# A change to a kernel

A Trainium2 kernel in Tile for eight cores. Each change is traced through the code before it is run; then its result is given, and at the end why.

## The inputs

From the reference program:

~~~python
D_MODEL = 1024
BATCH = 1
SEQ = 512
DEPTH = 2
N_META = 16
BLOCK_Q = 128
MIX_WIDTH = D_MODEL // 2
V_HEAD_DIM = 64
MLA_HEADS = MIX_WIDTH // V_HEAD_DIM
QK_NOPE_DIM = 64
QK_ROPE_DIM = 32
QK_HEAD_DIM = QK_NOPE_DIM + QK_ROPE_DIM
Q_LORA_RANK = 3 * D_MODEL // 8
KV_LORA_RANK = D_MODEL // 4
ROPE_BASE = 10000.0
CONV_WIDTH = MIX_WIDTH
CONV_K = 3
S5_WIDTH = MIX_WIDTH
S5_GROUP = 16
S5_GROUPS = S5_WIDTH // S5_GROUP
S5_STATE = 64
N_BRANCH = 3
D_FF = 128 * ((8 * D_MODEL // 3 + 127) // 128)
ALPHA = (2.0 * DEPTH) ** 0.25
BETA = (8.0 * DEPTH) ** -0.25
LN_EPS = 1e-5
RMS_EPS = 1e-6
IN_SPLITS = (Q_LORA_RANK, KV_LORA_RANK, QK_ROPE_DIM, CONV_WIDTH, CONV_WIDTH, CONV_WIDTH, S5_WIDTH, N_BRANCH * D_MODEL)
D_IN = sum(IN_SPLITS)
kernel_name = "hybrid_mla_shortconv_s5_deepnorm_macaron"
~~~

The reference program's inputs, by name, type and shape, before any split over the cores:

~~~text
x: bfloat16 [1, 512, 1024]
meta: bfloat16 [16, 1024]
ffn1_w_gate: bfloat16 [2, 1024, 2816]
ffn1_w_up: bfloat16 [2, 1024, 2816]
ffn1_w_down: bfloat16 [2, 2816, 1024]
ln1_g: bfloat16 [2, 1024]
ln1_b: bfloat16 [2, 1024]
w_in: bfloat16 [2, 1024, 5792]
mla_q_norm_g: bfloat16 [2, 384]
mla_w_uq: bfloat16 [2, 384, 768]
mla_kv_norm_g: bfloat16 [2, 256]
mla_w_ukv: bfloat16 [2, 256, 1024]
mla_w_o: bfloat16 [2, 512, 1024]
conv_w: bfloat16 [2, 3, 512]
conv_b: bfloat16 [2, 512]
conv_w_out: bfloat16 [2, 512, 1024]
s5_a_re: bfloat16 [2, 32, 64]
s5_a_im: bfloat16 [2, 32, 64]
s5_log_dt: bfloat16 [2, 32]
s5_b_re: bfloat16 [2, 32, 64, 16]
s5_b_im: bfloat16 [2, 32, 64, 16]
s5_c_re: bfloat16 [2, 32, 16, 64]
s5_c_im: bfloat16 [2, 32, 16, 64]
s5_d: bfloat16 [2, 32, 16]
s5_w_glu: bfloat16 [2, 512, 512]
s5_b_glu: bfloat16 [2, 512]
s5_w_out: bfloat16 [2, 512, 1024]
w_o: bfloat16 [2, 1024, 1024]
ln2_g: bfloat16 [2, 1024]
ln2_b: bfloat16 [2, 1024]
ffn2_w_gate: bfloat16 [2, 1024, 2816]
ffn2_w_up: bfloat16 [2, 1024, 2816]
ffn2_w_down: bfloat16 [2, 2816, 1024]
ln3_g: bfloat16 [2, 1024]
ln3_b: bfloat16 [2, 1024]
~~~

## The kernel

This version passes the check below. Parts that the changes do not touch are left out, as marked.

~~~python
import math
import numpy as np
import ml_dtypes
from concourse import mybir
import concourse.bass as bass
G = [list(range(8))]
ACT = mybir.ActivationFunctionType
OP = mybir.AluOpType
BF = mybir.dt.bfloat16
F32 = mybir.dt.float32
I32 = mybir.dt.int32
T, H, S, NT, F = 528, 264, 8, 33, 8
QB = 88
ALPHA = math.sqrt(2.0)
PI = math.pi
TURN = 6.283185
MAGIC = 1.5 * 2.0 ** 23
def input_shard_spec():
    a = ("core_a", "core_b", "hbm")
    col = (None, None, a)
    row = (None, a, None)
# ... lines 22 to 32 left out
def _consts():
    pos = np.arange(T, dtype=np.float32)
# ... lines 35 to 63 left out
def kernel(tc, ins, outs):
    nc = tc.nc
    V, A, P, PE, SP = nc.vector, nc.scalar, nc.gpsimd, nc.tensor, nc.sync
    from contextlib import ExitStack
    es = ExitStack()
    with es:
        cp = es.enter_context(tc.sbuf_pool(name="cp", bufs=1))
        wp = es.enter_context(tc.sbuf_pool(name="wp", bufs=1))
        ffp = es.enter_context(tc.sbuf_pool(name="ffp", bufs=2))
        xp = es.enter_context(tc.sbuf_pool(name="xp", bufs=2))
        sp = es.enter_context(tc.sbuf_pool(name="sp", bufs=2))
        pp = es.enter_context(tc.psum_pool(name="pp", bufs=3))
        ps1 = es.enter_context(tc.psum_pool(name="ps1", bufs=2))
        def pair():
# ... lines 78 to 85 stand in the diff
        cst = cp.tile([128, 128 + QB + 2], BF, name="cst")
        sel, mask, selr = cst[:, 0:128], cst[:, 128:128 + QB], cst[:, 128 + QB:130 + QB]
# ... lines 88 to 104 stand in the diff
        W = [dict(), dict()]
        def load_ffn(l, nm):
            wg = ffp.tile([128, 8, 352], BF, name="wg", tag="wg")
            wu = ffp.tile([128, 8, 352], BF, name="wu", tag="wu")
            wd = ffp.tile([128, 3, 1024], BF, name="wd", tag="wd")
            SP.dma_start(out=wg[:], in_=ins[nm + "_w_gate"][l].rearrange("(k p) c -> p k c", p=128))
            SP.dma_start(out=wu[:], in_=ins[nm + "_w_up"][l].rearrange("(k p) c -> p k c", p=128))
            W[l][nm] = (wg, wu, wd)
        def load_down(l, nm):
            wd = W[l][nm][2]
            d = ins[nm + "_w_down"][l]
            SP.dma_start(out=wd[:, 0:2, :], in_=d[0:256].rearrange("(k p) c -> p k c", p=128))
            SP.dma_start(out=wd[0:96, 2, :], in_=d[256:352])
        def load_win(l):
            w = wp.tile([128, 8, 768], BF, name="win", tag="win")
            src = ins["w_in"][l].rearrange("(k p) c -> p k c", p=128)
            P.memset(w[:, :, 80:96], 0.0)
            SP.dma_start(out=w[:, :, 0:48], in_=src[:, :, bass.ds(pid * 48, 48)])
            SP.dma_start(out=w[:, :, 48:80], in_=src[:, :, bass.ds(pid * 32 + 384, 32)])
            SP.dma_start(out=w[:, :, 96:128], in_=src[:, :, 640:672])
# ... lines 125 to 131 left out
        def load_mix(l):
# ... lines 133 to 136 left out
            glu = wp.tile([128, 4, 128], BF, name="glu", tag="glu")
            wo = wp.tile([128, 1024], BF, name="wo", tag="wo")
            def rows(dst, name, k):
                src = ins[name][l].rearrange("(r k j) c -> k r j c", r=8, k=k)
                for i in range(k):
                    SP.dma_start(out=dst[:, i], in_=src[i])
            rows(uq[:, :, 0:96], "mla_w_uq", 3)
            rows(wkv[:], "mla_w_ukv", 2)
            P.tensor_scalar(uq[:, :, 96:112], uq[:, :, 80:96], -1.0, 0.0, OP.mult, OP.add)
            P.tensor_copy(uq[:, :, 112:128], uq[:, :, 64:80])
            P.memset(glu[:, :, 0:64], 0.0)
            rows(glu[:, :, 64:128], "s5_w_glu", 4)
            for i, nm in enumerate(("mla_w_o", "conv_w_out", "s5_w_out")):
                rows(wout[:, i], nm, 4)
            SP.dma_start(out=wo[:], in_=ins["w_o"][l])
            d["uq"], d["wkv"] = uq, wkv
            d["out"], d["glu"], d["wo"] = wout, glu, wo
        lnraw = cp.tile([96, 128], BF, name="lnraw")
        prm = cp.tile([128, 3, 4], BF, name="prm")
        braw = cp.tile([128, 2, 4, 16], BF, name="braw")
# ... lines 157 to 184 stand in the diff
        SP.dma_start(out=tqd[:], in_=nc.inline_tensor(k_f32, name="kf32")[:, :])
        load_mix(0)
        load_ffn(0, "ffn2")
        load_down(0, "ffn2")
        load_ffn(1, "ffn1")
        load_down(1, "ffn1")
        load_win(1)
# ... lines 192 to 198 stand in the diff
            ps = single((128, 8, 128), BF)
# ... lines 200 to 206 stand in the diff
            xo = xp.tile([128, 8, NT], F32, name="xr%d" % h, tag="xr%d" % h)
            V.tensor_copy(xo[:], xg[h][1][:, :, bass.ds(pidv * NT, NT)])
            xown[h] = xo
        ones = cp.tile([128, 128], BF, name="ones")
        P.memset(ones[:], 1.0 / 1024)
        lnp = cp.tile([128, 6, 2, 8], F32, name="lnp")
        def prep_ln():
            ps = single((128, 1024), BF)
            PE.transpose(ps[:, 0:96], lnraw[:, :], ident[0:96, 0:96])
            V.tensor_copy(lnp[:].rearrange("p a l f -> p (a l f)"), ps[:, 0:96])
        smf = cp.tile([128, 2, 8], F32, name="smf")
        tabC = cp.tile([128, 4, T], BF, name="tabC")
        tabS = cp.tile([128, 4, T], BF, name="tabS")
        mag = cp.tile([128, 4], F32, name="mag")
        BT = cp.tile([128, 8, 128], BF, name="BT")
        CT = cp.tile([128, 8, 128], BF, name="CT")
# ... lines 223 to 247 stand in the diff
            V.tensor_sub(sc[:], sc[:], nn[:])
            A.activation(sc[:], sc[:], ACT.Sin, scale=TURN)
            nr, ni, den, t1, t2 = t4("nr"), t4("ni"), t4("den"), t4("t1"), t4("t2")
            cr, ci = t4("cr"), t4("ci")
            V.tensor_mul(nr[:], mag[:], sc[:, 0])
            V.tensor_scalar(nr[:], nr[:], -1.0, None, OP.add)
            V.tensor_mul(ni[:], mag[:], sc[:, 1])
# ... lines 255 to 260 left out
            V.tensor_add(t1[:], t1[:], t2[:])
            V.tensor_mul(cr[:], t1[:], den[:])
            V.tensor_mul(t1[:], ni[:], are)
# ... lines 264 to 274 stand in the diff
            V.tensor_mul(b2[:], braw[:, 1], cib)
            V.tensor_sub(bb[:, 0].rearrange("p l t h -> p (l t) h"), b1[:], b2[:])
            V.tensor_mul(b1[:], braw[:, 1], crb)
            V.tensor_mul(b2[:], braw[:, 0], cib)
            V.tensor_add(bb[:, 1].rearrange("p l t h -> p (l t) h"), b1[:], b2[:])
            for c in range(2):
                for t in range(2):
                    for g in range(2):
# ... lines 283 to 293 stand in the diff
                        V.tensor_scalar(Y[64:128, :, t, c, g * 64:g * 64 + 64], craw[64:128, :, c],
# ... lines 295 to 352 stand in the diff
            def rhs(self, f):
                return xg[self.h][1][:, f]
            def out(self, ap):
                return ap
        class XG:
            def __init__(self, t):
                self.t = t
            def rhs(self, f):
                return self.t[:, :, f * NT:f * NT + NT]
# ... lines 362 to 365 left out
        def evac_rows(h, mm, scale):
            for j in range(4):
                ps = pair()
                for i in range(2):
                    mm(2 * j + i, ps[:, i, 0:H])
                o = m8[h][:].rearrange("p s (f t) -> p f s t", f=8)[:, 2 * j:2 * j + 2]
                src = ps[:, :, 0:H].rearrange("p f (s t) -> p f s t", s=8)
                for i in range(2):
                    if j % 2:
# ... lines 375 to 380 stand in the diff
            hs = sp.tile([128, 3, H], BF, name="hs", tag="hs")
            for m in range(3):
                n = 128 if m < 2 else 96
                ps = pair()
                for i, w in enumerate((wg, wu)):
                    for f in range(8):
                        PE.matmul(x.out(ps[0:n, i, 0:H]), w[:, f, m * 128:m * 128 + n], x.rhs(f),
                                  start=f == 0, stop=f == 7)
                t = sp.tile([128, H], F32, name="ft", tag="ft")
# ... lines 390 to 401 stand in the diff
            y = yi[0:p].bitcast(F32)
            V.tensor_scalar(yi[0:p], v.bitcast(I32), 1, None, OP.logical_shift_right)
            V.tensor_scalar(yi[0:p], yi[0:p], -1.0, 1597463007.0, OP.mult, OP.add)
            t = sp.tile([128, n], F32, name="rt" + tag, tag="rt" + tag)
            V.tensor_mul(t[0:p], y, v)
            V.tensor_mul(t[0:p], t[0:p], y)
            V.scalar_tensor_tensor(t[0:p], t[0:p], -10.0 / 3.0, t[0:p], OP.add, OP.mult)
            V.scalar_tensor_tensor(y, t[0:p], 5.0, y, OP.add, OP.mult)
            return y
        def layer_norm(l, i, h, last=False):
            pz = single()
            for r in range(8):
                PE.matmul(pz[:, 0:H], ident, rv[h][:, r], start=r == 0, stop=r == 7)
            z = sp.tile([128, 8, NT], F32, name="lnz", tag="lnz")
            V.scalar_tensor_tensor(z[:].rearrange("p f t -> p (f t)"), xown[h][:].rearrange("p f t -> p (f t)"),
                                   ALPHA, pz[:, 0:H], OP.mult, OP.add)
# ... lines 418 to 423 stand in the diff
            ms = sp.tile([128, NT], F32, name="lnm", tag="lnm")
            A.activation(ms[:], ps[:, 0:NT], ACT.Square)
            mb = ps[:, 0:NT].unsqueeze(1).broadcast_to([128, 8, NT])
            V.tensor_sub(z[:], z[:], mb)
            vr = sp.tile([128, NT], F32, name="lnv", tag="lnv")
            V.scalar_tensor_tensor(vr[:], ps[:, NT:2 * NT], 1e-5, ms[:], OP.add, OP.subtract)
            vr = rsqrt(vr[:], NT, 128, "ln")
            V.scalar_tensor_tensor(z[:], z[:], 0.375, vr.unsqueeze(1).broadcast_to([128, 8, NT]), OP.mult, OP.mult)
            xf = xp.tile([128, 8, NT], F32, name="xr%d" % h, tag="xr%d" % h)
            for f in range(8):
                g, b = lnp[:, 2 * i, l, f:f + 1], lnp[:, 2 * i + 1, l, f:f + 1]
                if f % 2:
                    A.activation(xf[:, f], z[:, f], ACT.Identity, scale=g, bias=b)
                else:
                    V.tensor_scalar(xf[:, f], z[:, f], g, b, OP.mult, OP.add)
            xo = sp.tile([128, 8, NT], BF, name="xo", tag="xo")
            V.tensor_copy(xo[:], xf[:])
            xown[h] = xf
            if last:
                ps = single((128, 8, 128), BF)
                for f in range(8):
# ... lines 445 to 451 stand in the diff
            if i == 0:
                xl = sp.tile([128, 8, NT], BF, name="xl", tag="xl")
                V.tensor_sub(xl[:], xf[:], xo[:])
                low = xg[h][(l * 3 + i + 1) % 2]
                gather(low[:], xl[:].rearrange("p f t -> p (f t)"), "R p f -> S p R f")
# ... lines 457 to 464 left out
        def proj_a(l, h):
            d = L[h]
            ps = single()
            proj_tile(l, h, 0, ps[:, 0:H], fine=True)
            kc = d["kc"] = kcs[h]
            hs = slice(H * h, H * h + H)
            V.tensor_mul(kc[0:32], ps[96:128, 0:H], tkc[:, hs])
            V.tensor_mul(kc[32:64], ps[96:128, 0:H], tqd[96:128, hs])
            sq = sp.tile([128, H], BF, name="csq", tag="csq")
            A.activation(sq[0:80], ps[0:80, 0:H], ACT.Square)
            PE.matmul(ps[:, 0:H], sel[0:80], sq[0:80], start=False, stop=True, skip_group_check=True)
            cs = sp.tile([128, H], BF, name="cs", tag="cs")
            A.activation(cs[0:96], ps[0:96, 0:H], ACT.Copy, scale=smf[0:96, l, 6:7])
            gather(cg[h][:], cs[0:96], "R (k j) t -> S (R j) k t", k=6, j=16)
        def proj_b(l, h):
            d = L[h]
            ps = pair()
            proj_tile(l, h, 128, ps[:, 0, 0:H], fine=True)
            bu = sp.tile([128, H], BF, name="bu%d" % h, tag="bu%d" % h, bufs=1)
            A.copy(bu[64:128], ps[64:128, 0, 0:H])
            b32 = sp.tile([64, H], F32, name="b32", tag="b32")
            A.copy(b32[:], ps[0:64, 0, 0:H])
            d["bu"] = bu
            proj_tile(l, h, 256, ps[:, 1, 0:H], fine=True)
            xb = sp.tile([128, H], F32, name="xb", tag="xb")
            A.copy(xb[64:128], ps[0:64, 1, 0:H])
            uc = ucs[l]
# ... lines 492 to 497 stand in the diff
                for c in range(2):
                    PE.matmul(ps[:, c, 0:H], BT[64:128, (l * 2 + t) * 2 + c, :], bu[64:128], start=True, stop=True)
                A.copy(bs[:, t], ps[:, :, 0:H])
            hs = slice(H * h, H * h + H)
            cb = tabC[:, 2 * l:2 * l + 2, hs].unsqueeze(2).broadcast_to([128, 2, 2, H])
            sb_ = tabS[:, 2 * l:2 * l + 2, hs].unsqueeze(2).broadcast_to([128, 2, 2, H])
            d["cb"], d["sb"] = cb, sb_
            pr = sp.tile([128, 2, 2, H], BF, name="pr", tag="pr", bufs=1)
            qr = sp.tile([128, 2, 2, H], BF, name="qr", tag="qr", bufs=1)
            for t in range(2):
                V.tensor_mul(pr[:, t], bs[:, t], cb[:, t])
                V.tensor_mul(qr[:, t], bs[:, t], sb_[:, t])
            V.tensor_add(bs[:, :, 0], pr[:, :, 0], qr[:, :, 1])
            V.tensor_sub(bs[:, :, 1], pr[:, :, 1], qr[:, :, 0])
            z = sp.tile([128, 2, 2, H], BF, name="z%d" % h, tag="z%d" % h, bufs=1)
            zp = L[0].get("z") if h else None
            for t in range(2):
                for c in range(2):
                    V.tensor_tensor_scan(z[:, t, c], mag[:, 2 * l + t:2 * l + t + 1].broadcast_to([128, H]),
                                         bs[:, t, c],
                                         zp[:, t, c, H - 1:H] if h else 0.0, OP.mult, OP.add)
            d["z"] = z
            e2 = sp.tile([128, H], BF, name="e2", tag="e2")
            d["e2"] = e2
            y = sp.tile([64, H], F32, name="cy", tag="cy")
            o = H * h
            V.tensor_scalar(y[:], uc[:, o:o + H], smf[0:64, l, 0:1], smf[0:64, l, 3:4], OP.mult, OP.add)
            V.scalar_tensor_tensor(y[:], uc[:, o + 1:o + 1 + H], smf[0:64, l, 1:2], y[:], OP.mult, OP.add)
            V.scalar_tensor_tensor(y[:], uc[:, o + 2:o + 2 + H], smf[0:64, l, 2:3], y[:], OP.mult, OP.add)
            V.tensor_mul(e2[0:64], y[:], b32[:])
        def proj_c(l, h):
            d = L[h]
            gt = sp.tile([128, 3, H], F32, name="gt%d" % h, tag="gt%d" % h, bufs=1)
            for i in range(3):
# ... lines 532 to 538 stand in the diff
            pr = sp.tile([128, 2, 2, H], BF, name="pr2", tag="pr", bufs=1)
            qr = sp.tile([128, 2, 2, H], BF, name="qr2", tag="qr", bufs=1)
            for t in range(2):
                V.tensor_mul(pr[:, t], z[:, t], d["cb"][:, t])
                V.tensor_mul(qr[:, t], z[:, t], d["sb"][:, t])
            ps = single()
            y = ps[:, 0:H]
            PE.matmul(y, Dm[64:128, l], d["bu"][64:128], start=True, stop=False)
            for t in range(2):
                i = (l * 2 + t) * 2
                PE.matmul(y, CT[:, i], pr[:, t, 0], start=False, stop=False)
                PE.matmul(y, CT[:, i + 1], pr[:, t, 1], start=False, stop=False)
                PE.matmul(y, CTn[:, i // 2], qr[:, t, 1], start=False, stop=False)
                PE.matmul(y, CT[:, i + 1], qr[:, t, 0], start=False, stop=t == 1)
            r = slice(64, 128)
            sq = sp.tile([128, H], F32, name="gsq", tag="gsq", bufs=1)
            A.activation(sq[r], ps[r, 0:H], ACT.Square)
            V.tensor_scalar(sq[r], sq[r], 0.044715, 1.0, OP.mult, OP.add)
            V.tensor_mul(sq[r], sq[r], ps[r, 0:H])
            th = sp.tile([128, H], BF, name="gth", tag="gth")
            A.activation(th[r], sq[r], ACT.Tanh, scale=math.sqrt(2 / PI))
            V.scalar_tensor_tensor(d["e2"][r], th[r], 1.0, ps[r, 0:H], OP.add, OP.mult)
            gather(e2g[h], d["e2"][:], "R (k j) t -> S (R j) k t", k=8, j=16)
        def glu(l, h):
            d = L[h]
            ps = single()
            for k in range(4):
                PE.matmul(ps[:, 0:H], W[l]["glu"][:, k], e2g[h][:, 4 + k], start=k == 0, stop=k == 3)
            r = slice(64, 128)
            th = sp.tile([128, H], BF, name="uth", tag="gth")
            A.activation(th[r], ps[r, 0:H], ACT.Tanh, scale=0.25, bias=bgl[r, l:l + 1])
            e3 = sp.tile([128, H], BF, name="e3", tag="e3")
            V.scalar_tensor_tensor(e3[r], th[r], 1.0, d["e2"][r], OP.add, OP.mult)
            gather(e3g[h], e3[r], "R (k j) t -> S (R j) k t", k=4, j=16)
        def attn(l, h):
            d = L[h]
            c = cg[h]
# ... lines 576 to 580 left out
            v6 = sp.tile([128, 6], F32, name="v6", tag="v6")
            sv = st[0:QB, 0:6].rearrange("p (b a) -> p a b", a=2)
            V.tensor_scalar(v6[0:QB, 0:3], sv[:, 1], 1.0 / 256, 1e-6, OP.mult, OP.add)
            V.tensor_scalar(v6[0:QB, 3:6], sv[:, 0], 1.0 / 384, 1e-6, OP.mult, OP.add)
            rs = rsqrt(v6[0:QB], 6, QB, "at")
            V.tensor_scalar(rs[:, 3:6], rs[:, 3:6], 0.375 * 96 ** -0.5, None, OP.mult)
# ... lines 587 to 590 left out
                              start=k == 0, stop=k == 1)
            kt = kts[h]
# ... lines 593 to 598 stand in the diff
                PE.matmul(ps[:, b * QB:b * QB + QB], kt[0:QB, b], identf[0:QB, 0:QB], start=False, stop=b == 2)
            kl = kls[l]
# ... lines 601 to 605 left out
            qf = sp.tile([128, H], F32, name="qf", tag="qf", bufs=1)
            V.tensor_mul(qf[:], ps[:, 0:H], tq[:, hs])
            qh = sp.tile([128, H], BF, name="qh", tag="qh")
            A.copy(qh[:], qf[:])
# ... lines 610 to 615 stand in the diff
                s = pair()
                sf = s[:].rearrange("p a b -> p (a b)")
                qs = qh[:, qb * QB:qb * QB + QB]
                lo = min(nk - QB, 512)
                segs = [(0, nk - QB), (nk - QB, nk)]
                base = nk - QB
                doff = base if nk <= 512 else 512
                qsl = ql[:, qb * QB:qb * QB + QB]
                for a, b in ((qs, kh), (qs, kl), (qsl, kh)):
                    if base:
                        PE.matmul(sf[0:QB, 0:base], a, b[:, 0:base], start=a is qs and b is kh,
                                  stop=a is qsl, skip_group_check=True)
                    PE.matmul(sf[0:QB, doff:doff + QB], a, b[:, base:nk],
# ... lines 629 to 635 stand in the diff
                    V.tensor_scalar(mx[0:QB, 1:2], mx[0:QB, 0:1], rq, -1.0, OP.mult, OP.mult)
                    A.activation(pt[0:QB, 0:nk], sf[0:QB, 0:nk], ACT.Exp, bias=mx[0:QB, 1:2], scale=rq,
                                 accum_out=mx[0:QB, 2:3])
                else:
                    V.reduce_max(mx[0:QB, 0:1], sf[0:QB, 0:base], axis=mybir.AxisListType.X)
                    V.reduce_max(mx[0:QB, 1:2], sf[0:QB, doff:doff + QB], axis=mybir.AxisListType.X)
                    V.tensor_scalar(mx[0:QB, 1:2], mx[0:QB, 0:1], mx[0:QB, 1:2], -1.0, OP.max, OP.mult)
                    V.tensor_mul(mx[0:QB, 1:2], mx[0:QB, 1:2], rq)
                    A.activation(pt[0:QB, 0:base], sf[0:QB, 0:base], ACT.Exp, bias=mx[0:QB, 1:2], scale=rq,
                                 accum_out=mx[0:QB, 2:3])
                    A.activation(pt[0:QB, base:nk], sf[0:QB, doff:doff + QB], ACT.Exp, bias=mx[0:QB, 1:2], scale=rq,
                                 accum_out=mx[0:QB, 3:4])
# ... lines 648 to 653 stand in the diff
                pT = sp.tile([128, 6 * QB], BF, name="pT", tag="pT")
                (A.copy if qb % 2 else V.tensor_copy)(pT[0:QB, 0:nk], tp[0:QB, 0:nk])
                op = single()
# ... lines 657 to 662 stand in the diff
            wout = W[l]["out"]
            acc = []
            for i, src in ((1, e2g[h]), (0, e4g[h]), (2, e3g[h])):
                ps = single()
                for k in range(4):
                    PE.matmul(ps[:, 0:H], wout[:, i, k], src[:, k], start=k == 0, stop=k == 3)
                m = sp.tile([128, H], F32, name="mm", tag="mm", bufs=3)
                V.scalar_tensor_tensor(m[:], d["gt"][:, i], 1.0, ps[:, 0:H], OP.add, OP.mult)
                acc.append(m)
# ... lines 672 to 680 stand in the diff
            ucs.append(cp.tile([64, T + 2], F32, name="uc%d" % l))
            khs.append(cp.tile([128, T], BF, name="kh%d" % l))
            kls.append(cp.tile([128, T], BF, name="kl%d" % l))
            v = cp.tile([128, 6, 128], BF, name="vh%d" % l)
            P.memset(v[:, :, 64:128], 0.0)
            vhs.append(v)
        kcs, kts = [], []
        for h in range(2):
            k = cp.tile([128, H], F32, name="kc%d" % h)
            P.memset(k[64:128], 0.0)
            kcs.append(k)
# ... lines 692 to 723 stand in the diff
            for a in range(2):
                cs = slice(a * 512, a * 512 + 512)
                src = fin[h][a * NT:a * NT + NT]
                if h:
                    SP.dma_start(out=o[248:512, cs].rearrange("(r t) c -> t r c", r=8), in_=src)
# ... lines 729 to 734 stand in the diff
~~~

## The check

Each version is built for the chip and then run in the instruction-level simulator with its race detector on. The run must end, and the outputs must be finite and agree with the reference within bounds. A version can fail by a data race, a semaphore race, a deadlock, NaN or inf, wrong values, a read of memory that it has not written, or a refusal by the build. The simulator fills memory that was never written with NaN and refuses most reads of bytes that still belong to an earlier tile. Tile gives a tile its slot at its first write; tiles of one tag take their slots in the order in which the code first writes them, while other ready work may be reordered; a deadlock over slots is found when the kernel is built.

## Change 1, to the kernel above

~~~diff
--- before.py
+++ after.py
@@ -78,8 +78,6 @@
             return pp.tile([128, 2, 512], F32, name="pair", tag="pair")
         def single(shape=(128, 512), dt=F32):
             return ps1.tile(list(shape), dt, name="single", tag="single")
-        early_cm = tc.sbuf_pool(name="s5p", bufs=1)
-        early = early_cm.__enter__()
         k_id, k_cst, k_f32, k_tk = _consts()
         ident = cp.tile([128, 128], BF, name="ident")[:]
         SP.dma_start(out=ident, in_=nc.inline_tensor(k_id, name="kident")[:, :])
@@ -88,17 +86,49 @@
         tqd = cp.tile([128, T + 256], F32, name="tqd")
         tq, dup, identf = tqd[:, 0:T], tqd[:, T:T + 128], tqd[:, T + 128:T + 256]
         tkc = cp.tile([32, T], F32, name="tkc")
+        m8 = [cp.tile([128, 8, H], BF, name="m8%d" % h) for h in range(2)]
+        xg = [[cp.tile([128, 8, H], BF, name="xg%d%d" % (h, i)) for i in range(2)] for h in range(2)]
+        rv = [cp.tile([128, 8, H], BF, name="rv%d" % h) for h in range(2)]
+        cg = [cp.tile([128, 6, H], BF, name="cg%d" % h) for h in range(2)]
+        eb = [cp.tile([128, 16, H], BF, name="eb%d" % h) for h in range(2)]
+        e2g = [eb[h][:, 0:8] for h in range(2)]
+        e3g = [eb[h][:, 8:12] for h in range(2)]
+        e4g = [eb[h][:, 12:16] for h in range(2)]
+        fin = [eb[h][0:2 * NT].rearrange("p s f -> p (s f)")[:, 0:4096].rearrange("p (s f) -> p s f", s=8)
+               for h in range(2)]
+        flat = lambda lst: [t[:] for row in lst for t in (row if isinstance(row, list) else [row])]
+        cc = es.enter_context(tc.collective(
+            replica_groups=G, sems=44,
+            shared_outs=flat([xg[0], xg[1], rv, cg, eb])))
+        nsem = [0]
+        def nxt():
+            nsem[0] += 1
+            return cc.sems[nsem[0] - 1]
+        def reduce_scatter(h, i):
+            s = nxt()
+            inc = cc.remote_dma_broadcast_einops(rv[h][:], m8[h][:], remote_sem=s,
+                                                 rearrange="R p S f -> S p R f")
+            cc.wait_inc(s, inc, acquire=[rv[h][:]])
+        def gather(dst, src, pat, **sizes):
+            s = nxt()
+            inc = cc.remote_dma_broadcast_einops(dst, src, remote_sem=s, repeat=pat, sizes=sizes or None)
+            cc.wait_inc(s, inc, acquire=[dst])
+        def tmp2(tag):
+            t = sp.tile([128, 2, 2, H], BF, name="t" + tag, tag=tag, bufs=1)
+            return t[:].rearrange("p a b t -> p (a b t)")
+        def tmp3(tag):
+            t = sp.tile([128, 3, H], F32, name="t" + tag, tag=tag, bufs=1)
+            return t[:].rearrange("p a t -> p (a t)").bitcast(BF)[:, 0:1024]
         blocks = [(0, 16, None), (16, 128, 0), (144, 120, 128),
                   (264, 128, 248), (392, 128, 376), (520, 8, 504)]
-        m8 = [cp.tile([128, 8, H], BF, name="m8%d" % h) for h in range(2)]
         mv = [m[:].rearrange("p s f -> p (s f)") for m in m8]
-        xr = [early.tile([16, 1024], BF, name="xr0"), mv[0][:, 0:1024],
-              early.tile([128, 1024], BF, name="xr2"), mv[1][:, 0:1024], mv[1][:, 1024:2048], mv[0][:, 1024:2048]]
+        xr = [tmp3("gt0"), mv[0][:, 0:1024],
+              tmp3("gt1"), mv[1][:, 0:1024], mv[1][:, 1024:2048], mv[0][:, 1024:2048]]
         def load_block(i):
             t0, n, r = blocks[i]
             src = ins["meta"][:, :] if r is None else ins["x"][0, r:r + n, :]
             SP.dma_start(out=xr[i][0:n, :], in_=src)
-        for i in range(3):
+        for i in (1, 0, 2):
             load_block(i)
         pid = SP.partition_id()
         pidv = V.partition_id()
@@ -157,28 +187,28 @@
         craw = cp.tile([128, 2, 2, 64], BF, name="craw")
         sm = cp.tile([128, 2, 8], BF, name="sm")
         P.memset(sm[:], 1.0)
-        A.dma_start(out=prm[:, 0, :], in_=ins["s5_a_re"].rearrange("l (t g) n -> (g n) l t", g=2))
-        A.dma_start(out=prm[:, 1, :], in_=ins["s5_a_im"].rearrange("l (t g) n -> (g n) l t", g=2))
+        P.dma_start(out=prm[:, 0, :], in_=ins["s5_a_re"].rearrange("l (t g) n -> (g n) l t", g=2))
+        P.dma_start(out=prm[:, 1, :], in_=ins["s5_a_im"].rearrange("l (t g) n -> (g n) l t", g=2))
         for g in range(2):
-            A.dma_start(out=prm[g * 64:g * 64 + 64, 2, :],
+            P.dma_start(out=prm[g * 64:g * 64 + 64, 2, :],
                         in_=ins["s5_log_dt"].rearrange("l (t g) -> g l t", g=2)[g].partition_broadcast(64))
-        A.dma_start(out=braw[:, 0], in_=ins["s5_b_re"].rearrange("l (t g) n h -> (g n) l t h", g=2))
-        A.dma_start(out=braw[:, 1], in_=ins["s5_b_im"].rearrange("l (t g) n h -> (g n) l t h", g=2))
+        P.dma_start(out=braw[:, 0], in_=ins["s5_b_re"].rearrange("l (t g) n h -> (g n) l t h", g=2))
+        P.dma_start(out=braw[:, 1], in_=ins["s5_b_im"].rearrange("l (t g) n h -> (g n) l t h", g=2))
         load_ffn(0, "ffn1")
         for c, nm in enumerate(("s5_c_re", "s5_c_im")):
-            A.dma_start(out=craw[64:128, :, c, :], in_=ins[nm].rearrange("l g h n -> (g h) l n"))
+            P.dma_start(out=craw[64:128, :, c, :], in_=ins[nm].rearrange("l g h n -> (g h) l n"))
         for i, nm in enumerate(("ln1_g", "ln1_b", "ln2_g", "ln2_b", "ln3_g", "ln3_b")):
-            A.dma_start(out=lnraw[16 * i:16 * i + 16, :], in_=ins[nm].rearrange("l (f p) -> (l f) p", p=128))
+            P.dma_start(out=lnraw[16 * i:16 * i + 16, :], in_=ins[nm].rearrange("l (f p) -> (l f) p", p=128))
         load_down(0, "ffn1")
         for i in range(3, 6):
             load_block(i)
         cw = cp.tile([64, 6], BF, name="cw")
-        A.dma_start(out=cw[:], in_=ins["conv_w"].rearrange("l k c -> c (l k)"))
-        A.dma_start(out=sm[0:64, :, 3:4], in_=ins["conv_b"].rearrange("l c -> c l").unsqueeze(2))
-        A.dma_start(out=sm[64:128, :, 4:5], in_=ins["s5_b_glu"].rearrange("l c -> c l").unsqueeze(2))
-        A.dma_start(out=sm[64:128, :, 5:6], in_=ins["s5_d"].rearrange("l g h -> (g h) l").unsqueeze(2))
-        A.dma_start(out=sm[0:48, :, 6:7], in_=ins["mla_q_norm_g"].rearrange("l c -> c l").unsqueeze(2))
-        A.dma_start(out=sm[48:80, :, 6:7], in_=ins["mla_kv_norm_g"].rearrange("l c -> c l").unsqueeze(2))
+        P.dma_start(out=cw[:], in_=ins["conv_w"].rearrange("l k c -> c (l k)"))
+        P.dma_start(out=sm[0:64, :, 3:4], in_=ins["conv_b"].rearrange("l c -> c l").unsqueeze(2))
+        P.dma_start(out=sm[64:128, :, 4:5], in_=ins["s5_b_glu"].rearrange("l c -> c l").unsqueeze(2))
+        P.dma_start(out=sm[64:128, :, 5:6], in_=ins["s5_d"].rearrange("l g h -> (g h) l").unsqueeze(2))
+        P.dma_start(out=sm[0:48, :, 6:7], in_=ins["mla_q_norm_g"].rearrange("l c -> c l").unsqueeze(2))
+        P.dma_start(out=sm[48:80, :, 6:7], in_=ins["mla_kv_norm_g"].rearrange("l c -> c l").unsqueeze(2))
         load_win(0)
         SP.dma_start(out=cst[:], in_=nc.inline_tensor(k_cst, name="kcst")[:, :])
         SP.dma_start(out=tkc[:], in_=nc.inline_tensor(k_tk, name="ktk")[:, :])
@@ -192,7 +222,6 @@
         load_mix(1)
         load_ffn(1, "ffn2")
         load_down(1, "ffn2")
-        xg = [[cp.tile([128, 8, H], BF, name="xg%d%d" % (h, i)) for i in range(2)] for h in range(2)]
         def transpose_block(i):
             t0, n, r = blocks[i]
             h, t0 = divmod(t0, H)
@@ -200,7 +229,7 @@
             for f in range(8):
                 PE.transpose(ps[:, f, 0:n], xr[i][0:n, f * 128:f * 128 + 128], ident[0:n, 0:n])
             (V.tensor_copy if i % 2 else A.copy)(xg[h][1][:, :, t0:t0 + n], ps[:, :, 0:n])
-        for i in range(3):
+        for i in (1, 0, 2):
             transpose_block(i)
         xown = [None, None]
         def own0(h):
@@ -223,25 +252,25 @@
         CTn = cp.tile([128, 4, 128], BF, name="CTn")
         Dm = cp.tile([128, 2, 128], BF, name="Dm")
         bgl = cp.tile([128, 2], F32, name="bgl")
-        def prep_s5(sb):
+        def prep_s5():
             P.tensor_copy(smf[:], sm[:])
             P.tensor_copy(smf[0:64, :, 0:3], cw[:].rearrange("p (l k) -> p l k", l=2))
             P.tensor_scalar(bgl[:], smf[:, :, 4], 0.5, 0.0, OP.mult, OP.add)
-            pf = sb.tile([128, 3, 4], F32, name="pf")
+            pf = cp.tile([128, 3, 4], F32, name="pf")
             P.tensor_copy(pf[:], prm[:])
             are, aim = pf[:, 0, :], pf[:, 1, :]
             def t4(nm):
-                return sb.tile([128, 4], F32, name=nm)
+                return cp.tile([128, 4], F32, name=nm)
             dt, th, dm = t4("dt"), t4("th"), t4("dm")
             A.activation(dt[:], pf[:, 2, :], ACT.Exp)
             V.tensor_mul(th[:], dt[:], aim)
             V.tensor_mul(dm[:], dt[:], are)
             A.activation(mag[:], dm[:], ACT.Exp)
-            nn = sb.tile([128, 2, 4], F32, name="nn")
+            nn = cp.tile([128, 2, 4], F32, name="nn")
             V.tensor_scalar(th[:], th[:], 1 / (2 * PI), None, OP.mult)
             V.tensor_scalar(nn[:, 0], th[:], MAGIC, -MAGIC, OP.add, OP.add)
             V.tensor_sub(th[:], th[:], nn[:, 0])
-            sc = sb.tile([128, 2, 4], F32, name="sc")
+            sc = cp.tile([128, 2, 4], F32, name="sc")
             V.tensor_scalar(sc[:, 0], th[:], 0.25, None, OP.add)
             V.tensor_copy(sc[:, 1], th[:])
             V.tensor_scalar(nn[:], sc[:], MAGIC, -MAGIC, OP.add, OP.add)
@@ -264,11 +293,11 @@
             V.tensor_mul(t2[:], nr[:], aim)
             V.tensor_sub(t1[:], t1[:], t2[:])
             V.tensor_mul(ci[:], t1[:], den[:])
-            X = sb.tile([128, 2, 2, 2, 128], BF, name="X", tag="XY")
-            P.memset(X[:], 0.0)
-            b1 = sb.tile([128, 4, 16], F32, name="b1")
-            b2 = sb.tile([128, 4, 16], F32, name="b2")
-            bb = sb.tile([128, 2, 2, 2, 16], F32, name="bb")
+            X = tmp2("z1")[:, 0:1024].rearrange("p (l t c x) -> p l t c x", l=2, t=2, c=2)
+            P.memset(X, 0.0)
+            b1 = cp.tile([128, 4, 16], F32, name="b1")
+            b2 = cp.tile([128, 4, 16], F32, name="b2")
+            bb = cp.tile([128, 2, 2, 2, 16], F32, name="bb")
             crb = cr[:].unsqueeze(2).broadcast_to([128, 4, 16])
             cib = ci[:].unsqueeze(2).broadcast_to([128, 4, 16])
             V.tensor_mul(b1[:], braw[:, 0], crb)
@@ -283,11 +312,11 @@
                         o = 64 + (2 * t + g) * 16
                         P.tensor_copy(X[g * 64:g * 64 + 64, :, t, c, o:o + 16],
                                       bb[g * 64:g * 64 + 64, c, :, t, :])
-            mk = sb.tile([128, 4], F32, name="mk")
+            mk = cp.tile([128, 4], F32, name="mk")
             V.reduce_sum(mk[64:128, :], ident[64:128, 64:128].rearrange("p (a b) -> p a b", a=4),
                          axis=mybir.AxisListType.X)
-            Y = sb.tile([128, 2, 2, 2, 128], BF, name="Y", tag="XY")
-            P.memset(Y[:], 0.0)
+            Y = tmp2("z1")[:, 0:1024].rearrange("p (l t c x) -> p l t c x", l=2, t=2, c=2)
+            P.memset(Y, 0.0)
             for t in range(2):
                 for g in range(2):
                     for c in range(2):
@@ -295,58 +324,31 @@
                                         mk[64:128, 2 * t + g:2 * t + g + 1], 1.0 - 2.0 * c, OP.mult, OP.mult)
             for src, dst in ((X, BT), (Y, CT)):
                 ps = single((128, 8, 128), BF)
-                sv = src[:].rearrange("p l t c x -> p (l t c) x")
+                sv = src.rearrange("p l t c x -> p (l t c) x")
                 for i in range(8):
                     PE.transpose(ps[:, i, :], sv[:, i, :], ident)
                 V.tensor_copy(dst[:], ps[:])
             V.tensor_scalar(CTn[:], CT[:].rearrange("p (i c) x -> p i c x", c=2)[:, :, 0], -1.0, None, OP.mult)
             for l in range(2):
                 V.tensor_scalar(Dm[:, l], ident, smf[:, l, 5:6], None, OP.mult)
-            posi = sb.tile([128, T], I32, name="posi", tag="ar", bufs=2)
-            pos = sb.tile([128, T], F32, name="pos")
-            P.iota(posi[:], pattern=[[1, T]], base=0, channel_multiplier=0)
-            P.tensor_copy(pos[:], posi[:])
+            posi = tmp2("pr").bitcast(I32)
+            pos = tmp2("z0").bitcast(F32)
+            P.iota(posi, pattern=[[1, T]], base=0, channel_multiplier=0)
+            P.tensor_copy(pos, posi)
             for i in range(4):
                 for tab, ph in ((tabC, 0.25), (tabS, 0.0)):
-                    ar = sb.tile([128, T], F32, name="ar", tag="ar", bufs=2)
-                    an = sb.tile([128, T], F32, name="an", tag="an", bufs=1)
-                    V.tensor_scalar(ar[:], pos[:], th[:, i:i + 1], ph, OP.mult, OP.add)
-                    V.tensor_scalar(an[:], ar[:], MAGIC, -MAGIC, OP.add, OP.add)
-                    V.tensor_sub(ar[:], ar[:], an[:])
-                    A.activation(tab[:, i, :], ar[:], ACT.Sin, scale=TURN)
-        prep_s5(early)
+                    ar = tmp2("qr" if ph else "pr").bitcast(F32)
+                    an = tmp2("bs").bitcast(F32)
+                    V.tensor_scalar(ar, pos, th[:, i:i + 1], ph, OP.mult, OP.add)
+                    V.tensor_scalar(an, ar, MAGIC, -MAGIC, OP.add, OP.add)
+                    V.tensor_sub(ar, ar, an)
+                    A.activation(tab[:, i, :], ar, ACT.Sin, scale=TURN)
+        prep_s5()
         prep_ln()
         for i in range(3, 6):
             transpose_block(i)
         own0(0)
         own0(1)
-        early_cm.__exit__(None, None, None)
-        ep = es.enter_context(tc.sbuf_pool(name="ep", bufs=1))
-        rv = [cp.tile([128, 8, H], BF, name="rv%d" % h) for h in range(2)]
-        cg = [cp.tile([128, 6, H], BF, name="cg%d" % h) for h in range(2)]
-        eb = [ep.tile([128, 16, H], BF, name="eb%d" % h) for h in range(2)]
-        e2g = [eb[h][:, 0:8] for h in range(2)]
-        e3g = [eb[h][:, 8:12] for h in range(2)]
-        e4g = [eb[h][:, 12:16] for h in range(2)]
-        fin = [eb[h][0:2 * NT].rearrange("p s f -> p (s f)")[:, 0:4096].rearrange("p (s f) -> p s f", s=8)
-               for h in range(2)]
-        flat = lambda lst: [t[:] for row in lst for t in (row if isinstance(row, list) else [row])]
-        cc = es.enter_context(tc.collective(
-            replica_groups=G, sems=44,
-            shared_outs=flat([xg[0], xg[1], rv, cg, eb])))
-        nsem = [0]
-        def nxt():
-            nsem[0] += 1
-            return cc.sems[nsem[0] - 1]
-        def reduce_scatter(h, i):
-            s = nxt()
-            inc = cc.remote_dma_broadcast_einops(rv[h][:], m8[h][:], remote_sem=s,
-                                                 rearrange="R p S f -> S p R f")
-            cc.wait_inc(s, inc, acquire=[rv[h][:]])
-        def gather(dst, src, pat, **sizes):
-            s = nxt()
-            inc = cc.remote_dma_broadcast_einops(dst, src, remote_sem=s, repeat=pat, sizes=sizes or None)
-            cc.wait_inc(s, inc, acquire=[dst])
         class X0:
             def __init__(self, h):
                 self.h = h
@@ -375,6 +377,7 @@
                         V.tensor_scalar(o[:, i], src[:, i], scale, None, OP.mult)
                     else:
                         A.activation(o[:, i], src[:, i], ACT.Copy, scale=scale)
+                yield
         def ffn(l, nm, h, ri):
             wg, wu, wd = W[l][nm]
             x = xcur[h]
@@ -390,12 +393,13 @@
                 A.activation(t[0:n], ps[0:n, 0, 0:H], ACT.Tanh, scale=0.5)
                 V.scalar_tensor_tensor(t[0:n], t[0:n], 1.0, ps[0:n, 0, 0:H], OP.add, OP.mult)
                 V.tensor_mul(hs[0:n, m], t[0:n], ps[0:n, 1, 0:H])
+                yield
             def mm(f, out):
                 for k in range(3):
                     n = 128 if k < 2 else 96
                     PE.matmul(out, wd[0:n, k, f * 128:f * 128 + 128], hs[0:n, k],
                               start=k == 0, stop=k == 2)
-            evac_rows(h, mm, 0.25)
+            yield from evac_rows(h, mm, 0.25)
             reduce_scatter(h, ri)
         def rsqrt(v, n, p, tag):
             yi = sp.tile([128, n], I32, name="rq" + tag, tag="rq" + tag)
@@ -418,6 +422,7 @@
             zz = sp.tile([128, 8, 2, NT], BF, name="zz", tag="zz")
             A.activation(zz[:, :, 1], z[:], ACT.Square)
             V.tensor_copy(zz[:, :, 0], z[:])
+            yield
             ps = single()
             for f in range(8):
                 PE.matmul(ps[:, 0:2 * NT], ones[:], zz[:, f].rearrange("p a t -> p (a t)"), start=f == 0, stop=f == 7)
@@ -445,7 +450,8 @@
                     PE.transpose(ps[0:NT, f, :], xo[:, f, :], ident)
                 xt = m8[h][0:NT].rearrange("p s f -> p (s f)")[:, 0:1024]
                 V.tensor_copy(xt, ps[0:NT].rearrange("p f c -> p (f c)"))
-                return xt
+                store(h, xt)
+                return
             dst = xg[h][(l * 3 + i) % 2]
             gather(dst[:], xo[:].rearrange("p f t -> p (f t)"), "R p f -> S p R f")
             xcur[h] = XG(dst)
@@ -492,6 +498,7 @@
             if h == 0:
                 P.memset(uc[:, 0:2], 0.0)
             V.tensor_mul(uc[:, 2 + H * h:2 + H * h + H], ps[64:128, 1, 0:H], xb[64:128])
+            yield
             bs = sp.tile([128, 2, 2, H], BF, name="bs", tag="bs", bufs=1)
             for t in range(2):
                 ps = pair()
@@ -532,7 +539,8 @@
                 ps = single()
                 proj_tile(l, h, 384 + 128 * i, ps[:, 0:H])
                 A.activation(gt[:, i], ps[:, 0:H], ACT.Tanh, scale=0.5)
-            d["gt"] = gt
+                d["gt"] = gt
+                yield
         def s5_y(l, h):
             d = L[h]
             z = d["z"]
@@ -593,6 +601,7 @@
             for b in range(3):
                 V.tensor_scalar(kt[0:QB, b, 0:64], ps[0:QB, b * 128:b * 128 + 64], rs[:, b:b + 1], 0.375, OP.mult, OP.mult)
                 V.tensor_scalar(vh[0:QB, 3 * h + b, 0:64], ps[0:QB, b * 128 + 64:b * 128 + 128], rs[:, b:b + 1], 0.375, OP.mult, OP.mult)
+            yield
             ps = single()
             PE.matmul(ps[:, 0:H], dup, d["kc"][:], start=True, stop=False)
             for b in range(3):
@@ -610,6 +619,8 @@
             ql = sp.tile([128, H], BF, name="ql", tag="ql")
             V.tensor_sub(ql[:], qf[:], qh[:])
             ot = sp.tile([64, H], BF, name="ot", tag="ot")
+            yield
+            pts = []
             for qb in range(3):
                 gb = 3 * h + qb
                 nk = (gb + 1) * QB
@@ -629,7 +640,7 @@
                               start=a is qs and b is kh and (base == 0 or doff == 512), stop=False, skip_group_check=True)
                 PE.matmul(sf[0:QB, doff:doff + QB], ident[0:QB, 0:QB], mask[0:QB], start=False, stop=True, skip_group_check=True)
                 mx = sp.tile([128, 4], F32, name="mx", tag="mx")
-                pt = sp.tile([128, 6 * QB], BF, name="pt", tag="pt")
+                pt = sp.tile([128, 6 * QB], BF, name="pt", tag="pt", bufs=3)
                 rq = rs[:, 3 + qb:4 + qb]
                 if nk <= 512:
                     V.reduce_max(mx[0:QB, 0:1], sf[0:QB, 0:nk], axis=mybir.AxisListType.X)
@@ -648,6 +659,12 @@
                     V.tensor_add(mx[0:QB, 2:3], mx[0:QB, 2:3], mx[0:QB, 3:4])
                 V.reciprocal(mx[0:QB, 3:4], mx[0:QB, 2:3])
                 V.tensor_scalar(pt[0:QB, 0:nk], pt[0:QB, 0:nk], mx[0:QB, 3:4], None, OP.mult)
+                pts.append(pt)
+                yield
+            for qb in range(3):
+                gb = 3 * h + qb
+                nk = (gb + 1) * QB
+                pt = pts[qb]
                 tp = single((128, 6 * QB), BF)
                 for b in range(gb + 1):
                     PE.transpose(tp[0:QB, b * QB:b * QB + QB], pt[0:QB, b * QB:b * QB + QB], ident[0:QB, 0:QB])
@@ -657,6 +674,8 @@
                 for b in range(gb + 1):
                     PE.matmul(op[:, 0:QB], vh[0:QB, b, :], pT[0:QB, b * QB:b * QB + QB], start=b == 0, stop=b == gb)
                 A.copy(ot[:, qb * QB:qb * QB + QB], op[0:64, 0:QB])
+                if qb < 2:
+                    yield
             gather(e4g[h], ot[:], "R (k j) t -> S (R j) k t", k=4, j=16)
         def mix(l, h):
             d = L[h]
@@ -672,9 +691,10 @@
             V.tensor_add(acc[0][:], acc[0][:], acc[1][:])
             mx = sp.tile([128, H], BF, name="mx", tag="mixb")
             V.scalar_tensor_tensor(mx[:], acc[2][:], 0.25, acc[0][:], OP.mult, OP.add)
+            yield
             def mm(f, out):
                 PE.matmul(out, W[l]["wo"][:, f * 128:f * 128 + 128], mx[:], start=True, stop=True)
-            evac_rows(h, mm, 0.5)
+            yield from evac_rows(h, mm, 0.5)
             reduce_scatter(h, 1)
         ucs, khs, kls, vhs = [], [], [], []
         for l in range(2):
@@ -692,32 +712,6 @@
             k = cp.tile([128, 3, 128], F32, name="kt%d" % h)
             P.memset(k[:, :, 64:128], 0.0)
             kts.append(k)
-        for l in range(2):
-            ffn(l, "ffn1", 0, 0)
-            layer_norm(l, 0, 0)
-            ffn(l, "ffn1", 1, 0)
-            proj_a(l, 0)
-            proj_b(l, 0)
-            proj_c(l, 0)
-            layer_norm(l, 0, 1)
-            proj_a(l, 1)
-            s5_y(l, 0)
-            attn(l, 0)
-            glu(l, 0)
-            proj_b(l, 1)
-            proj_c(l, 1)
-            mix(l, 0)
-            s5_y(l, 1)
-            attn(l, 1)
-            glu(l, 1)
-            layer_norm(l, 1, 0)
-            mix(l, 1)
-            layer_norm(l, 1, 1)
-            ffn(l, "ffn2", 0, 2)
-            if l == 0:
-                layer_norm(l, 2, 0)
-                ffn(l, "ffn2", 1, 2)
-                layer_norm(l, 2, 1)
         def store(h, xt):
             gather(fin[h], xt, "R t (a f) -> S (a t) R f", a=2)
             o = outs[0][0]
@@ -729,6 +723,75 @@
                 else:
                     SP.dma_start(out=o[0:17, cs], in_=src[16:NT, 0])
                     SP.dma_start(out=o[17:248, cs].rearrange("(r t) c -> t r c", r=7), in_=src[:, 1:8])
-        store(0, layer_norm(1, 2, 0, last=True))
-        ffn(1, "ffn2", 1, 2)
-        store(1, layer_norm(1, 2, 1, last=True))
+        def run(*gens):
+            for g in gens:
+                for _ in g or ():
+                    pass
+        def step(g, n=1):
+            for _ in range(n):
+                next(g, None)
+        def weave(main, side, at):
+            i = 0
+            for _ in main:
+                i += 1
+                if i in at:
+                    step(side)
+            run(side)
+        def once(f, *a):
+            f(*a)
+            return
+            yield
+        es.enter_context(tc.manual_schedule())
+        prev = None
+        for l in range(2):
+            a = ffn(l, "ffn1", 0, 0)
+            if l == 0:
+                run(a)
+            else:
+                weave(a, layer_norm(0, 2, 1), (2, 3))
+            weave(ffn(l, "ffn1", 1, 0), layer_norm(l, 0, 0), (2, 3))
+            cA, bA, lnB = proj_c(l, 0), proj_b(l, 0), layer_norm(l, 0, 1)
+            step(cA, 2)
+            proj_a(l, 0)
+            step(lnB)
+            step(bA)
+            step(lnB, 2)
+            run(bA)
+            run(cA)
+            cB, bB, at = proj_c(l, 1), proj_b(l, 1), attn(l, 0)
+            step(at)
+            step(cB)
+            step(at)
+            step(cB)
+            step(at)
+            proj_a(l, 1)
+            s5_y(l, 0)
+            step(at)
+            step(bB)
+            step(at)
+            step(at)
+            step(bB, 2)
+            step(at)
+            run(cB)
+            run(at)
+            glu(l, 0)
+            at, mx = attn(l, 1), mix(l, 0)
+            step(at, 2)
+            step(at)
+            s5_y(l, 1)
+            step(mx)
+            step(at)
+            run(mx)
+            step(at)
+            step(at)
+            step(at)
+            run(at)
+            glu(l, 1)
+            lnA, mx = layer_norm(l, 1, 0), mix(l, 1)
+            step(lnA)
+            step(mx)
+            step(lnA, 2)
+            run(mx)
+            weave(ffn(l, "ffn2", 0, 2), layer_norm(l, 1, 1), (2, 3))
+            weave(ffn(l, "ffn2", 1, 2), layer_norm(l, 2, 0, last=l == 1), (2, 3))
+        run(layer_norm(1, 2, 1, last=True))
~~~

### Trace

1. The hunks, in order.
 - The `early` pool `s5p` goes.
 - `rv`, `cg`, `eb`, the collective, `reduce_scatter` and `gather` move up. `eb` now comes from `cp`, no longer from `ep`.
 - `tmp2` and `tmp3` borrow `sp` tags z0, z1, pr, qr, bs, gt0 and gt1. `xr[0]` and `xr[2]` use gt0 and gt1. Blocks load and transpose as (1, 0, 2).
 - The small loads move from `A` to `P`.
 - `prep_s5` puts its small tiles in `cp` and X, Y, pos, ar, an in borrowed tags.
 - `evac_rows`, `ffn`, `layer_norm`, `proj_b`, `proj_c`, `attn` and `mix` become generators. `pt` gets `bufs=3`.
 - The layer loop is woven under `tc.manual_schedule()`.

2. Shapes of the borrowed tiles. `tmp2` is 2·2·264 = 1056 bf16, which is 528 words = T, so `bitcast(I32)` fits `pattern=[[1, T]]`. X uses 1024 of them as (2,2,2,128). `tmp3` is 792 fp32, or 1584 bf16, cut to 1024, the width of a block. Later users `z%d`, `pr`, `qr`, `bs` and `gt%d` have those sizes and `bufs=1`. Shapes close.

3. Does Y deadlock behind X in the single z1 slot? `P.memset(Y, 0.0)` precedes the transposes that read X in the code. This lies before `manual_schedule` is entered, where ready work may be reordered. The transposes of X need only P's copies into X and a PSUM single whose predecessors are the block transposes. They can run, X is released, and Y's memset follows. The old `tag="XY"` with `bufs=1` had the same shape. For ar, i = 0 takes qr and then pr, and pr frees once `P.tensor_copy(pos, posi)` has read it. No cycle.

4. Loads on `P`. These are plain same-dtype copies, so SWDGE may carry them. The largest, `braw`, has 128·8 = 1024 runs per DMA. `P.memset(sm[:], 1.0)` stays ahead of the partial loads into `sm`, a tracked overlap. Closed.

5. Semaphore count. Per (l, h) there are three reduce-scatters, three layer-norm gathers (the last one being `store`), one low gather, and cg, e2g, e3g, e4g: 11. Times four is 44, equal to `sems=44`. Each name is used once, so no wait can be met by another increment.

6. Generators and slots.
 - `ffn` has 3 + 4 = 7 yields; each pair of banks is evacuated before its yield.
 - `layer_norm` has one yield, with `pz` already read.
 - `attn` has yields after kt, after ql, three in the score loop and two in the output loop: 7.
 - For l = 0, the trip `step(at)` runs after `proj_a(l, 0)`. The next ones interleave cB. `proj_a(l, 1)` and `s5_y(l, 0)` come before `step(bB, 2)`, so bs, pr and qr of half 0 are done before half 1 writes them.
 - Three `pt` are live and three slots exist; the second `attn` starts after `run(at)`.
 - `e2` holds two halves in two slots; `glu(l, 0)` precedes the next layer's `proj_b`.
 - The last trip, l = 1, passes `last=True` and calls `store`, defined by then.
 No slot cycle appears in the printed order. How `manual_schedule` treats the earlier `load_win(1)` and `load_mix(1)`, which wait for layer 0, is not shown.

7. Remote buffers. Can a peer overwrite `rv[h]` or `xg[h]` while it is read here? A peer's `reduce_scatter(h, 1)` needs gathers from this core that follow its `layer_norm(l, 0, h)`. The low gather into `xg[h][1]` needs this core's `reduce_scatter(h, 0)`, hence its finished `ffn`. The data chain orders both.

8. Space. Is the total near the limit? Old: `eb` (16896) reused the room of `early` (about 16096). New: `eb` stands in `cp`, and the small `prep_s5` tiles are permanent. Growth is those tiles plus one more `pt` slot. The total is near 208 KiB, so bytes per partition are added, tiles padded to 32 B.
 - `cp` small and constant: ident 256, cst 448, tqd 3136, tkc 2112, lnraw 256, prm 32, braw 256, craw 512, sm 32, cw 32, ones 256, lnp 384, smf 64, mag 32, bgl 32 = 7840.
 - `cp` large: m8 8448, xg 16896, rv 8448, cg 6336, eb 16896 = 57024.
 - `cp` tables and state: tabC and tabS 8448, BT and CT 4096, CTn 1024, Dm 512, uc 4288, kh and kl 4224, vh 3072, kc 2112, kt 3072 = 30848.
 - `cp` new: pf 64, ten t4 320, nn 32, sc 32, mk 32, b1 and b2 512, bb 512 = 1504.
 `cp` = 97216.
 - `wp`: win 12288, glu 1024, wo 2048; from their uses uq 768, wkv 512, wout 3072 = 19712.
 - `ffp`: 2·(5632 + 5632 + 6144) = 34816. `xp`: 4·1056 = 4224.

9. `sp`, with slot counts.
 - hs 3200, ft 2112, lnz 2112, zz 2112, rsqrt tiles 768, lnm and lnv 640: 10944.
 - Pairs of 544: xo, xl, csq, cs, e2, gth, e3, qh, ql, ot, mixb, and bu0 with bu1: 12·1088 = 13056.
 - b32, xb, cy 6336; bs 2112; pr, qr 4224; z0, z1 4224; gt0, gt1 6336; gsq, qf 2112: 25344.
 - v6 64, mx 64, pt 3168, pT 2112, mm 3168: 8576.
 `sp` = 57920. Sum: 97216 + 19712 + 34816 + 4224 + 57920 = 213888.

10. The limit. The Trainium skill's SBUF page gives 224 KiB active less 16 KiB of descriptor scratch, about 208 KiB = 212992. The new sum is 896 above it, and tiles in left-out lines can only add. Cross-check on the old version: 213888 − 1504 − 1056 = 211328, which is 1664 below, consistent with its passing. Without any padding the new sum falls just below the limit, so the margin hangs on the 32-byte rounding and on "about 208".

11. Weighing. Order, slots, semaphores and remote buffers close as far as the lines show. Space does not: permanent `prep_s5` tiles and a third `pt` cost 2560 bytes where roughly 1664 were free. That would be met at build time, before anything runs. The shape inferred for three `wp` tiles and the exact limit leave doubt; next in line would be a build deadlock through the layer-1 loads. The forecast is a refusal for lack of SBUF space.

Verdict before the run: the build refuses it (chance of passing: 40 in 100).

### Result

The version was refused by the build.

~~~text
ValueError: Not enough space for pool "sp" with 56.5625 kb per partition, max_allocated=0 in MemoryType.SB. There was 55.53125 kb per partition left
Pool allocated at kernel.py:81
~~~

## Trying a fix

Steps 8 to 11 found it: step 9's `sp` sum, 57920, is the message's 56.5625 kb. The 55.53125 kb left is 56864 bytes, so 1056 are missing. The slip is `prep_s5` keeping one-time tiles in `cp`; idle `sp` tags can lend room and keep three `pt` slots.

~~~diff
--- before.py
+++ after.py
@@ -257,5 +257,5 @@
             P.tensor_copy(smf[0:64, :, 0:3], cw[:].rearrange("p (l k) -> p l k", l=2))
             P.tensor_scalar(bgl[:], smf[:, :, 4], 0.5, 0.0, OP.mult, OP.add)
-            pf = cp.tile([128, 3, 4], F32, name="pf")
+            pf = sp.tile([128, 3, 4], F32, name="pf", tag="qf", bufs=1)
             P.tensor_copy(pf[:], prm[:])
             are, aim = pf[:, 0, :], pf[:, 1, :]
@@ -267,9 +267,9 @@
             V.tensor_mul(dm[:], dt[:], are)
             A.activation(mag[:], dm[:], ACT.Exp)
-            nn = cp.tile([128, 2, 4], F32, name="nn")
+            nn = sp.tile([128, 2, 4], F32, name="nn", tag="lnm")
             V.tensor_scalar(th[:], th[:], 1 / (2 * PI), None, OP.mult)
             V.tensor_scalar(nn[:, 0], th[:], MAGIC, -MAGIC, OP.add, OP.add)
             V.tensor_sub(th[:], th[:], nn[:, 0])
-            sc = cp.tile([128, 2, 4], F32, name="sc")
+            sc = sp.tile([128, 2, 4], F32, name="sc", tag="lnv")
             V.tensor_scalar(sc[:, 0], th[:], 0.25, None, OP.add)
             V.tensor_copy(sc[:, 1], th[:])
@@ -296,7 +296,7 @@
             X = tmp2("z1")[:, 0:1024].rearrange("p (l t c x) -> p l t c x", l=2, t=2, c=2)
             P.memset(X, 0.0)
-            b1 = cp.tile([128, 4, 16], F32, name="b1")
-            b2 = cp.tile([128, 4, 16], F32, name="b2")
-            bb = cp.tile([128, 2, 2, 2, 16], F32, name="bb")
+            b1 = sp.tile([128, 4, 16], F32, name="b1", tag="ft")
+            b2 = sp.tile([128, 4, 16], F32, name="b2", tag="xb")
+            bb = sp.tile([128, 2, 2, 2, 16], F32, name="bb", tag="gsq", bufs=1)
             crb = cr[:].unsqueeze(2).broadcast_to([128, 4, 16])
             cib = ci[:].unsqueeze(2).broadcast_to([128, 4, 16])
@@ -313,5 +313,5 @@
                         P.tensor_copy(X[g * 64:g * 64 + 64, :, t, c, o:o + 16],
                                       bb[g * 64:g * 64 + 64, c, :, t, :])
-            mk = cp.tile([128, 4], F32, name="mk")
+            mk = sp.tile([128, 4], F32, name="mk", tag="v6")
             V.reduce_sum(mk[64:128, :], ident[64:128, 64:128].rearrange("p (a b) -> p a b", a=4),
                          axis=mybir.AxisListType.X)
~~~

Leaving `cp` are 64 + 32 + 32 + 256 + 256 + 512 + 32 = 1184 bytes, against 1056 missing, so 128 remain. Each borrowed `sp` tag already has a larger tile, so `sp` stays at 57920. The borrowers are last read inside `prep_s5`, before the layers' tiles of those tags, so no slot cycle is expected. The main risk is a fault hidden so far: a deadlock or race under `tc.manual_schedule()`, with the layer-1 loads first in line. Chance of passing: 70 in 100.

The patched version passed the check.

The pass confirms that the room suffices and that the lent tags bring no deadlock; the patched version was not run on a chip. The patch cures the fault for the check. It keeps every part of the change and gives up only separate room: the borrowed tags' later tiles now wait for `prep_s5` to finish with those slots. The ten `t4` tiles stay in `cp` and could move likewise. No run tested one hunk alone.

## Why change 1 failed

The rule comes from the message: all pools open together must fit one partition. Before the change, `prep_s5` built its small tiles in `early`, and that pool was closed before `ep` took over its room for `eb`. `eb` itself costs nothing new, since it held 16896 bytes in `ep`. The growth is 1504 bytes in `cp` and one more `pt` slot of 6·88·2 = 1056 bytes, 2560 in all, so 1504 were free before.

On a chip. The build refuses this version, so no program exists and nothing reaches a chip.

The trace in hindsight. The forecast was right. Steps 8 to 10 decided it. Step 10's "896 above it" is right for the tiles it lists and the limit it takes, but it is 160 bytes less than the message's shortfall. Those bytes lie outside `sp`, in left-out lines or in the limit, taken as "about 208 KiB". Hence step 11's "roughly 1664 were free" should be 1504. Step 4's "128·8 = 1024 runs" is false: `braw[:, 0]` has 128·4 = 512 runs of 16. Step 7's "low gather into `xg[h][1]`" holds for l = 0 only; for l = 1 the index `(l * 3 + i + 1) % 2` gives 0. The `wp` sizes of three tiles were inferred from uses. The doubt about a deadlock through the layer-1 loads is settled: the patched version keeps those loads and that order, and it passed.

To carry over. When a change moves temporaries from a pool that was closed early into one open for the whole kernel, or raises a `bufs` count, add up every pool in padded bytes and compare the growth with the free room.
